# A change to a kernel

A Trainium2 kernel in raw Bass. Each change is traced through the code before it is run; then its result is given, and at the end why.

## The inputs

From the reference program:

~~~python
D_MODEL = 1024
BATCH = 1
SEQ = 256
DEPTH = 2
MIX_WIDTH = D_MODEL // 2
N_BRANCH = 3
A_HEAD_DIM = 64
A_HEADS = MIX_WIDTH // A_HEAD_DIM
A_WIDTH = A_HEADS * A_HEAD_DIM
A_RANK_W = 64
A_RANK_A = 64
A_RANK_G = 128
A_GN_EPS = 64e-5
B_KEY_DIM = 128
B_VAL_DIM = 128
B_HEADS = MIX_WIDTH // B_VAL_DIM
B_WIDTH = B_HEADS * B_VAL_DIM
B_CHUNK = 64
C_HEAD_DIM = 64
C_HEADS = MIX_WIDTH // C_HEAD_DIM
C_KV_HEADS = 2
C_WIDTH = C_HEADS * C_HEAD_DIM
IDX_HEADS = 4
IDX_DIM = C_HEAD_DIM
TOPK_MAX = 256
Q_BLOCK = 128
ROPE_THETA = 10000.0
D_FF = 2816
CONV_WIDTH = 3
NORM_EPS = 1e-6
A_COLS = 3 * A_WIDTH + A_RANK_W + A_RANK_A + A_RANK_G
B_COLS = 4 * B_WIDTH
C_COLS = C_WIDTH + 2 * C_KV_HEADS * C_HEAD_DIM + IDX_HEADS * IDX_DIM + IDX_DIM + IDX_HEADS
GATE_COLS = N_BRANCH * D_MODEL
IN_COLS = A_COLS + B_COLS + C_COLS + GATE_COLS
F32 = jnp.float32
FOX_HEADS = 8
FOX_HEAD_DIM = 64
MLA_HEADS = 8
MLA_Q_RANK = 256
MLA_KV_RANK = 128
MLA_NOPE_DIM = 64
MLA_ROPE_DIM = 32
def setup_inputs(seed=0):
    out = dict(first_inputs(seed))
    for name, value in second_inputs(seed + 1).items():
        if name != "x":
            out[name + "_2"] = value
    return out
def setup_inputs(seed=0):
    import zlib
    import numpy as np
    out = dict(_drawn_inputs(seed))
    spreads = {}
    factors = {'a_gn_g': 3.747,
     'a_gn_b': 3.289,
     'b_gn_g': 3.392,
     'b_gate_2': 2.734,
     'mla_q_norm_2': 4.513}
    for name, (base, spread) in spreads.items():
        noise = np.random.default_rng([zlib.crc32(name.encode()), seed]).standard_normal(out[name].shape)
        drawn = base * np.exp(spread * noise) if base else spread * noise
        out[name] = jnp.asarray(drawn.astype(out[name].dtype))
    for name, factor in factors.items():
        out[name] = (out[name] * factor).astype(out[name].dtype)
    return out
~~~

## The kernel

This version passes the check below. Parts that the changes do not touch are left out, as marked.

~~~python
from collections import namedtuple
from contextlib import ExitStack
import numpy as np
import concourse.bass as bass
from concourse import mybir
F32 = mybir.dt.float32
I32 = mybir.dt.int32
ALU = mybir.AluOpType
ACT = mybir.ActivationFunctionType
AX_X = mybir.AxisListType.X
P = 128
T = 256
NBLK = T // P
D = 1024
KT = D // P
DEPTH = 2
# ... lines 17 to 19 left out
HEADS = 8
# ... lines 21 to 32 left out
W_SCALE = 256.0
X_SCALE = 8.0
H_SCALE = 4.0
F16 = mybir.dt.float16
# ... lines 37 to 39 left out
PART_U = 1.0 / W_SCALE
# ... lines 41 to 43 left out
X_Q, X_K, X_V, X_F, X_CQ, X_CKV, X_KR, X_B, X_A, X_DQ, X_DK, X_DV, X_DZ = (
# ... lines 45 to 52 left out
    at, out = 0, {}
# ... lines 54 to 66 left out
GAINS = ([("%s_%d" % (name, l), KT) for name in ("mix1", "ffn1", "ffn2", "mix2", "ffn3")
          for l in range(DEPTH)] + [("fin1", KT), ("fin2", KT)])
CG, N_GAIN = columns(GAINS)
# ... lines 70 to 75 left out
GATE_JOBS = 12
# ... lines 77 to 124 left out
class Signals:
    def __init__(self, nc, ctx):
        self.nc, self.ctx, self.by_name, self.pool = nc, ctx, {}, []
# ... lines 128 to 134 left out
    def end(self):
        nums = sorted(s.num for s in self.by_name.values())
        assert nums == list(range(nums[0], nums[-1] + 1)), nums
        self.nc.all_engine_barrier(sems_to_clear=range(nums[0], nums[-1] + 1))
        self.by_name = {}
class Scoped:
    def __init__(self, sig, prefix):
        self.sig, self.prefix = sig, prefix
# ... lines 143 to 149 stand in the diff
    count = {}
    def say(ins, name):
        count[name] = count.get(name, 0) + 1
        ins.then_inc(sig(name), 1)
        eng.wait_ge(sig(name), count[name])
    def link(ins):
        say(ins, own)
    def need(name, n=1):
        eng.wait_ge(sig(name), n)
    return link, say, need
class Memory:
    def __init__(self, nc, ctx):
        def sb(name, shape, dt=F32):
            return ctx.enter_context(nc.sbuf_tensor(name, shape, dt))
# ... lines 164 to 167 left out
        self.scratch = sb("scratch", [P, 64 * 256])
        self.h = sb("residual", [P, KT, T])
        self.u_high = sb("normed_high", [P, KT, T], F16)
        self.u_low = sb("normed_low", [P, KT, T], F16)
        self.y = sb("branch_out", [P, 3 * MT_, T])
        self.par = sb("parameters", [P, N_PAR])
        self.gains = sb("norm_gains", [P, N_GAIN])
# ... lines 175 to 178 left out
        self.ps = ctx.enter_context(nc.psum_tensor("banks", [P, 8, 512], F32))
        self.gates = self.scratch[:, 40 * 256:64 * 256].rearrange("p (a t) -> p a t", t=T)
        self.beside_gates = self.scratch[:, 0:40 * 256]
    def c(self, name, width=P):
        return self.const[:, CC[name]:CC[name] + width]
    def c16(self, name):
        return self.c(name + "16", P // 2).bitcast(BF16)
class Cutter:
    def __init__(self, buffer):
        self.buffer, self.at = buffer, 0
# ... lines 189 to 198 left out
class Stream:
    def __init__(self, mem, pieces, full):
        self.mem, self.full, self.done = mem, full, {}
        self.at, self.jobs, self.source = [], [], []
        for dram, layer, jobs in pieces:
            self.at.append(len(self.jobs))
            self.jobs += jobs
            self.source += [(dram, layer, n) for n in range(len(jobs))]
    def load(self, sp, g):
        nk, n = self.jobs[g]
        dram, layer, at = self.source[g]
# ... lines 210 to 223 left out
    def high(self, act, nc, sig, g):
        self.arrived(act, g)
        if g - RING in self.done:
            act.wait_ge(*self.done[g - RING])
        nc.scalar.activation(self.part(self.mem.w_high, g), self.part(self.mem.ring, g), ACT.Copy,
                             scale=W_SCALE).then_inc(sig("highs"), 1)
    def low(self, dve, nc, sig, g, n):
        dve.wait_ge(sig("highs"), n + 1)
        nc.vector.scalar_tensor_tensor(out=self.part(self.mem.w_low, g),
                                       in0=self.part(self.mem.ring, g), scalar=W_SCALE,
                                       in1=self.part(self.mem.w_high, g), op0=ALU.mult,
                                       op1=ALU.subtract).then_inc(sig("lows"), 1)
    def weight(self, g, k, c0, m):
        n = self.jobs[g][1]
        at = slice(k * n + c0, k * n + c0 + m)
        return self.mem.w_high[:, g % RING, at], self.mem.w_low[:, g % RING, at]
def product(pe, out, weight, high, low, start, stop, skip=False):
    w_high, w_low = weight
    pe.matmul(out, w_high, high, start=start, stop=False, skip_group_check=skip)
    pe.matmul(out, w_high, low, start=False, stop=False, skip_group_check=skip)
    return pe.matmul(out, w_low, high, start=False, stop=stop, skip_group_check=skip)
def split(nc, act, dve, sig, x, high, low, scale, name, n):
    if act is not None:
        nc.scalar.activation(high, x, ACT.Copy, scale=scale).then_inc(sig(name + "_high"), 1)
# ... lines 248 to 252 left out
    still = mem.c("ident").bitcast(F16)
    for _ in range(count):
        pe.matmul(mem.ps[:, bank, 0:T], still[:, 0:P], still, start=True, stop=True)
def flat(ap):
    return ap.rearrange("p a t -> p (a t)")
class Norm:
    PIECES = ((0, 1), (1, 1), (2, 2), (4, 2), (6, 2))
    def __init__(self, mem, cut, sig, gain, ready, sums, spread, idle):
        self.mem, self.sig, self.ready = mem, sig, ready
        self.gain, self.sums, self.spread_bank = CG[gain], sums, spread
        self.idle_bank, self.summed = idle, 0
        self.u, self.scaled = cut(KT, T), cut(KT, T)
        self.stat, self.unread = cut(2), cut(1)
    def two(self, buffer, b):
        return buffer[:, 2 * b:2 * b + 2, :]
    def squares(self, act, nc, b):
# ... lines 269 to 276 left out
    def root(self, act, nc):
        act.wait_ge(self.sig("square_sums"), 1)
        nc.scalar.activation(self.stat.unsqueeze(2), self.mem.ps[:, self.sums:self.sums + 2, 0:1],
                             ACT.Sqrt, scale=1.0 / D, bias=self.mem.c("eps", 1)
                             ).then_inc(self.sig("root"), 1)
# ... lines 282 to 297 left out
    def sum_two(self, pe, b):
        assert b == self.summed
        self.summed += 1
        pe.wait_ge(self.sig("squares"), b + 1)
# ... lines 302 to 306 left out
        if b == 3:
            mm.then_inc(self.sig("square_sums"), 1)
    def sum(self, pe):
        for b in range(self.summed, 4):
            if b == 3:
                keep_clock(pe, self.mem, self.idle_bank, 8)
            self.sum_two(pe, b)
        keep_clock(pe, self.mem, self.idle_bank, 4)
    def spread(self, pe):
        pe.wait_ge(self.sig("inverse"), 1)
# ... lines 317 to 322 left out
    def inverse(self, dve, nc):
        dve.wait_ge(self.sig("root"), 1)
        nc.vector.reciprocal(self.stat, self.stat).then_inc(self.sig("inverse"), 1)
    def normed(self, dve, nc, k, n, out):
        dve.wait_ge(self.sig("gained"), k // 2 + 1)
        inverse = self.mem.ps[:, self.spread_bank, 0:T].unsqueeze(1).to_broadcast([P, n, T])
        nc.vector.tensor_tensor(out[:, k:k + n, :], self.scaled[:, k:k + n, :], inverse, ALU.mult
                                ).then_inc(self.sig("normed"), 1)
# ... lines 331 to 337 stand in the diff
    def gain_of(self, k):
        return self.mem.gains[:, self.gain + k:self.gain + k + 1]
    def two(self, buffer, b):
        return buffer[:, 2 * b:2 * b + 2, :]
    def raw_high(self, act, nc, b):
        self.ready(act, b)
        for k in (2 * b, 2 * b + 1):
            nc.scalar.activation(self.high_half[:, k, :], self.mem.h[:, k, :], ACT.Copy,
                                 scale=self.gain_of(k)).then_inc(self.sig("raw_high"), 1)
# ... lines 347 to 352 stand in the diff
            for high in highs:
                high(act)
        for b in range(4):
            self.raw_high(act, nc, b)
            if order == "between":
# ... lines 358 to 368 left out
    def raw_low(self, dve, nc, b):
        for k in (2 * b, 2 * b + 1):
            dve.wait_ge(self.sig("raw_high"), k + 1)
            nc.vector.scalar_tensor_tensor(out=self.low_half[:, k, :], in0=self.mem.h[:, k, :],
                                           scalar=self.gain_of(k), in1=self.high_half[:, k, :],
                                           op0=ALU.mult, op1=ALU.subtract
                                           ).then_inc(self.sig("raw_low"), 1)
    def add(self, pool, nc):
        link, say, need = linker(pool, self.sig, "pool_sums")
        first = self.two(self.wide, 0)
# ... lines 379 to 386 left out
    def sum(self, pe):
        pe.wait_ge(self.sig("totalled"), 1)
        for n in range(2):
            mm = pe.matmul(self.mem.ps[:, self.bank, 0:T], self.mem.c("ones"), self.total[:, n, :],
                           start=(n == 0), stop=(n == 1))
        mm.then_inc(self.sig("square_sums"), 1)
    def root(self, act, nc):
        act.wait_ge(self.sig("square_sums"), 1)
        nc.scalar.activation(self.inverse, self.mem.ps[:, self.bank, 0:T], ACT.Sqrt, scale=1.0 / D,
                             bias=self.mem.c("eps", 1)).then_inc(self.sig("root"), 1)
    def invert(self, dve, nc):
        dve.wait_ge(self.sig("root"), 1)
        nc.vector.reciprocal(self.inverse, self.inverse).then_inc(self.sig("inverse"), 1)
        dve.wait_ge(self.sig("inverse"), 1)
    def factor(self, n):
        return self.inverse.unsqueeze(1).to_broadcast([P, n, T])
    def scaled(self, pool, nc):
        pool.wait_ge(self.sig("inverse"), 1)
        for b in range(4):
            nc.gpsimd.tensor_tensor(self.two(self.wide, b), self.two(self.mem.h, b), self.factor(2),
                                    ALU.mult).then_inc(self.sig("scaled"), 1)
    def high(self, act, nc, b):
        act.wait_ge(self.sig("scaled"), b + 1)
        for k in (2 * b, 2 * b + 1):
            nc.scalar.activation(self.mem.u_high[:, k, :], self.wide[:, k, :], ACT.Copy,
                                 scale=self.gain_of(k)).then_inc(self.sig("u_high"), 1)
    def low(self, dve, nc, b):
        for k in (2 * b, 2 * b + 1):
            dve.wait_ge(self.sig("u_high"), k + 1)
            nc.vector.scalar_tensor_tensor(out=self.mem.u_low[:, k, :], in0=self.wide[:, k, :],
# ... lines 417 to 423 stand in the diff
    raw_high, raw_low = (halves[:, i * KT * T // 2:(i + 1) * KT * T // 2].bitcast(F16).rearrange(
        "p (k t) -> p k t", t=T) for i in range(2))
    norm = RawStart(mem, sig, gain, ready, bank, raw_high, raw_low)
    BANK_OF = [(0, 1, 3, 4)[i] if i < 4 else i % 2 for i in range(len(groups))]
# ... lines 428 to 431 left out
        stream.done[g] = (sig("tiles_done"), used[g])
    def early_low(dve, n):
        stream.low(dve, nc, sig, jobs[n], n)
    def raw_low_of(dve, b):
# ... lines 436 to 442 left out
        link, say, need = linker(dve, sig, "dve_ops")
        def leave(i):
            need("tiles_done", i + 1)
# ... lines 446 to 484 left out
        link, say, need = linker(act, sig, "act_ops")
        norm.enter(act, nc, [lambda act, g=g: stream.high(act, nc, sig, g) for g in jobs[:2]], order)
# ... lines 487 to 490 left out
            act.wait_ge(sig("tiles_done"), i + 1)
# ... lines 492 to 524 left out
    def bank_left(eng, i):
        if i < RAW_GROUPS:
            eng.wait_ge(sig("raw_out"), i + 1)
        else:
            eng.wait_ge(sig("bank_free"), i + 1 - (RAW_GROUPS if beside.keep is None else 0))
    def tensor(pe):
        def need(name, n=1):
            pe.wait_ge(sig(name), n)
        seen = 0
        for i, grp in enumerate(groups):
            before = [j for j in range(i) if BANK_OF[j] == BANK_OF[i]]
            if before:
                bank_left(pe, before[-1])
            order = ([(k, n) for k in range(KT) for n in range(len(grp))] if i == 0 else
# ... lines 539 to 550 left out
            mm.then_inc(sig("tiles_done"), 1)
            if i == sum_behind:
                if const_in is not None:
                    pe.wait_ge(const_in, 16)
                norm.sum(pe)
            for step in beside.tensor.get(i, ()):
                step(pe, need)
        for step in beside.tensor["end"]:
            step(pe, need)
    def pool(pl):
# ... lines 561 to 567 stand in the diff
    def __init__(self, mem, stream, tiles, banks, ahead, lows_ahead=0):
        self.mem, self.stream = mem, stream
        self.tiles, self.banks, self.ahead = tiles, banks, ahead
        self.lows_ahead = lows_ahead
        self.jobs = sorted({t[0] for t in tiles})
        self.done = {g: 1 + max(i for i, t in enumerate(tiles) if t[0] == g) for g in self.jobs}
        assert len(tiles) == len(banks)
# ... lines 575 to 581 left out
    def high(self, act, nc, sig, n):
        st, g = self.stream, self.jobs[n]
        st.arrived(act, g)
        if n >= RING:
            act.wait_ge(sig("fill_done"), self.done[g - RING])
        nc.scalar.activation(st.part(self.mem.w_high, g), st.part(self.mem.ring, g), ACT.Copy,
                             scale=W_SCALE).then_inc(sig("highs"), 1)
    def low(self, dve, nc, sig, n):
        st, g = self.stream, self.jobs[n]
        if n >= self.ahead:
            dve.wait_ge(sig("highs"), n - self.ahead + 1)
        nc.vector.scalar_tensor_tensor(out=st.part(self.mem.w_low, g), in0=st.part(self.mem.ring, g),
                                       scalar=W_SCALE, in1=st.part(self.mem.w_high, g),
                                       op0=ALU.mult, op1=ALU.subtract).then_inc(sig("lows"), 1)
# ... lines 596 to 598 left out
    def tensor(self, pe, sig, i):
        mem = self.mem
# ... lines 601 to 603 left out
        before = [t for t in range(i) if self.banks[t] == self.banks[i]]
        if before:
            pe.wait_ge(sig("fill_out"), before[-1] + 1)
# ... lines 607 to 614 left out
class Gates:
    def __init__(self, mem, stream, first, a, b, banks, plan, first_banks=()):
        self.mem, self.stream = mem, stream
        self.jobs = list(range(a, b))
        tiles, self.first = 2 * len(self.jobs), first
# ... lines 620 to 622 left out
    def bank(self, i):
# ... lines 624 to 633 left out
    def low(self, dve, nc, sig, n):
        self.stream.low(dve, nc, sig, self.first + self.jobs[n], n)
    def tensor(self, pe, sig, slot):
        mem = self.mem
        for i in self.slots[slot] if slot < len(self.slots) else ():
# ... lines 639 to 641 left out
            before = [t for t in range(i) if self.banks[t] == self.banks[i]]
# ... lines 643 to 664 left out
def merge_stage(nc, mem, sig, stream, first, bias, following):
    y_pair = mem.proj[:, 0:3 * MT_, :].bitcast(F16)
    m_pair = mem.proj[:, 3 * MT_:3 * MT_ + KT, :].bitcast(F16)
    cut = Cutter(mem.beside_gates)
# ... lines 669 to 672 left out
        stream.done[jobs[n]] = (sig("tiles_done"), 2 * (n + 1) if n < 6 else BR + n - 5)
    def high(act, n):
        stream.high(act, nc, sig, jobs[n])
# ... lines 676 to 710 left out
        link, say, need = linker(dve, sig, "dve_ops")
        def low(n):
            stream.low(dve, nc, sig, jobs[n], n)
# ... lines 714 to 726 left out
            need("tiles_done", i + 1)
# ... lines 728 to 746 left out
            need("tiles_done", BR + j + 1)
# ... lines 748 to 755 left out
    def tensor(pe):
        for i in range(BR):
# ... lines 758 to 769 left out
            mm.then_inc(sig("tiles_done"), 1)
        for j in range(WO):
# ... lines 772 to 775 left out
            order = ([(k, n) for k in range(KT) for n in range(2)] if j == 0 else
                     [(k, n) for n in range(2) for k in range(KT)])
            for k, n in order:
# ... lines 779 to 781 left out
                    pe.wait_ge(sig("m_low"), k // 2 + 1)
                mm = product(pe, mem.ps[:, j, n * T:(n + 1) * T],
                             stream.weight(jobs[6 + j], k, n * P, P), *pair(m_pair, k),
                             k == 0 and (n == 0 or j > 0), k == KT - 1, skip=(j == 0))
# ... lines 786 to 796 stand in the diff
    DOWN = PAIRS // 2
    jobs = list(range(first, first + PAIRS + DOWN))
    for n in range(len(jobs)):
        stream.done[jobs[n]] = ((sig("tiles_done"), n + 1) if n < len(jobs) - 1 else
                                (sig("down_done"), 4))
    def early_low(dve, n):
        low(dve, n)
    def raw_low(dve, b):
        norm.raw_low(dve, nc, b)
    def high(act, n):
# ... lines 807 to 814 stand in the diff
                sp.wait_ge(sig("hidden_low"), PAIRS)
                for load in loads:
                    load(sp).then_inc(sig("params"), 16)
            stream.load_next(sp, sig, first, n)
    def scalar(act):
        link, say, need = linker(act, sig, "act_ops")
        norm.enter(act, nc, [lambda act: high(act, 0), lambda act: high(act, 1)], order)
# ... lines 822 to 837 stand in the diff
                src = x[:, j % RB, 0, :]
            nc.scalar.activation(sg[:, j % RB, :], src, ACT.Silu).then_inc(sig("gate_silu"), 1)
        def hidden_high(j):
            need("hidden", j + 1)
# ... lines 842 to 898 stand in the diff
            say(nc.vector.scalar_tensor_tensor(out=h, in0=mem.ps[:, 4 + b, :],
                                               scalar=factor * PART_H, in1=h, op0=ALU.mult,
                                               op1=ALU.add), "residual")
            if b:
                following.raw_low(dve, b - 1)
        following.raw_low(dve, 3)
# ... lines 905 to 913 stand in the diff
                                    ).then_inc(sig("hidden"), 1)
# ... lines 915 to 935 stand in the diff
            pe.wait_ge(sig("hidden_low"), 2 * (i + 1))
            for o in range(KT):
                if i == DOWN - 1 and o == KT - 2:
                    following.sum_two(pe, 0)
# ... lines 940 to 943 left out
                                 x_of[:, T:2 * T], i == 0 and k == 0 and o % 2 == 0,
                                 i == DOWN - 1 and k == 1, skip=True)
                if i == DOWN - 1 and o % 2:
# ... lines 947 to 953 stand in the diff
        if store is not None:
            for b in range(4):
                sp.wait_ge(sig("normed"), b + 1)
# ... lines 957 to 976 left out
class Solver:
    def __init__(self, mem, mt, t, tt, x, c):
        self.mem, self.mt = mem, mt
        self.x = self.narrow(x)[0]
        self.t, spare = self.narrow(t)
# ... lines 982 to 989 left out
        mem, LV = self.mem, len(LEVELS)
# ... lines 991 to 1010 left out
    def halves(self, pe, bank, h, left, right):
        for at in (slice(0, HD), slice(HD, P)):
# ... lines 1013 to 1015 left out
    def tensor(self, pe, sig, n, beside={}):
        mem, LV = self.mem, len(LEVELS)
        low, high = slice(0, HD), slice(HD, P)
# ... lines 1019 to 1058 left out
    def scalar(self, act, nc, sig, n, beside={}):
        mem, LV = self.mem, len(LEVELS)
# ... lines 1061 to 1071 left out
    def vector(self, dve, nc, sig, n, link, say, beside={}):
        mem, LV = self.mem, len(LEVELS)
        low, high = slice(0, HD), slice(HD, P)
# ... lines 1075 to 1114 left out
    def __init__(self, mem, sig, wide, square, stat, heads, width, eps):
        self.mem, self.sig, self.wide, self.square = mem, sig, wide, square
        self.heads, self.width, self.eps = heads, width, eps
        self.total, self.spread = stat[:, 0:heads], stat[:, heads:2 * heads]
# ... lines 1119 to 1135 left out
    def root(self, act, nc, say, n):
        act.wait_ge(self.sig("variance"), n)
        say(nc.scalar.activation(self.spread, self.spread, ACT.Sqrt), "std")
    def scale(self, nc, link, say, need, n, src=None):
# ... lines 1140 to 1152 left out
        self.nc, self.mem, self.sig = nc, mem, sig
        cut = Cutter(mem.scratch)
# ... lines 1155 to 1178 left out
    def two(self, b):
        return self.mem.ps[:, b:b + 2, :].rearrange("p a (b t) -> p (a b) t", t=T)
# ... lines 1181 to 1221 left out
            link(V.tensor_tensor_scan(z[4][:, i, :], self.mem.c("ones", T), z[0][:, i, :], 0.0,
                                      ALU.mult, ALU.add))
# ... lines 1224 to 1255 left out
        link(V.scalar_tensor_tensor(out=ar.rearrange("p a q r t -> p (a q) r t")[:, :, 0, :],
                                    in0=q64(z[2]), scalar=-1.0, in1=q64(z[6]),
                                    op0=ALU.mult, op1=ALU.mult))
# ... lines 1259 to 1280 left out
        link(V.scalar_tensor_tensor(out=p_k[:, :, b1], in0=z[2][:, :, b1], scalar=-1.0,
                                    in1=z[4][:, :, b1], op0=ALU.mult, op1=ALU.mult))
# ... lines 1283 to 1303 left out
        say(A(flat(z[6]), flat(z[6]), ACT.Exp, scale=-KAPPA), "exps")
        say(A(flat(z[7]), flat(z[5]), ACT.Exp, scale=-KAPPA), "exps")
        say(A(flat(z[5]), flat(z[5]), ACT.Exp, scale=KAPPA), "exps")
# ... lines 1307 to 1316 left out
        for rows, weight, src, b in ((slice(0, HD), w_up_a_up, self.wa, 2),
                                     (slice(HD, P), w_up_a_up, self.wa, 4),
                                     (slice(0, P), g_up, self.gd, 6)):
# ... lines 1320 to 1340 left out
    def __init__(self, nc, mem, sig, t1, t2):
        self.nc, self.mem, self.sig, self.t1, self.t2 = nc, mem, sig, flat(t1), t2
        cut = Cutter(mem.small_w)
        self.key, self.cs = cut(MT_, T), cut(MT_, T)
        self.lb, self.lb_inv, self.lbt, self.still = cut(MT_), cut(MT_), cut(3, MT_), cut(1)
        self.f = mem.proj[:, B_F:B_F + MT_, :]
# ... lines 1347 to 1354 left out
        link(V.scalar_tensor_tensor(out=self.t1, in0=f, scalar=-1.0, in1=f, op0=ALU.mult, op1=ALU.max))
# ... lines 1356 to 1361 left out
        link(V.scalar_tensor_tensor(out=lb, in0=lbt[:, 2, :],
                                    scalar=self.mem.par[:, C1["layer"]:C1["layer"] + 1],
                                    in1=lbt[:, 0, :], op0=ALU.mult, op1=ALU.mult))
# ... lines 1365 to 1368 left out
        link(V.scalar_tensor_tensor(out=t1, in0=flat(self.f), scalar=0.0, in1=t1, op0=ALU.min,
                                    op1=ALU.subtract))
        link(V.tensor_tensor(t1, t1, flat(self.t2), ALU.add))
        for h in range(MT_):
            link(V.tensor_tensor_scan(self.cs[:, h, :], self.mem.c("ones", T),
                                      t1[:, h * T:(h + 1) * T], 0.0, ALU.mult, ALU.add))
# ... lines 1375 to 1384 left out
        link(A(self.t1, self.t1, ACT.Exp, scale=-1.0))
        link(A(t2, t2, ACT.Exp, scale=-1.0))
        say(A(self.t1, self.t1, ACT.Ln, bias=1.0), "log_terms")
# ... lines 1388 to 1392 left out
        say(A(flat(self.key), flat(self.f), ACT.Sigmoid, scale=-1.0), "forget_inverse")
# ... lines 1394 to 1437 left out
            def low(n):
                return lambda: fill.low(dve, nc, sig, n)
# ... lines 1440 to 1499 left out
            def high(n):
                return lambda: fill.high(act, nc, sig, n)
# ... lines 1502 to 1532 left out
            def need(name, n=1):
                pe.wait_ge(sig(name), n)
# ... lines 1535 to 1640 left out
    def flat(ap):
        return ap.rearrange("p a t -> p (a t)")
# ... lines 1643 to 1647 left out
    def two(b):
        return ps[:, b:b + 2, :].rearrange("p a (b t) -> p (a b) t", t=T)
# ... lines 1650 to 1736 left out
            def need(name, n=1):
                pe.wait_ge(sig(name), n)
# ... lines 1739 to 1936 left out
            def need(name, n=1):
                pe.wait_ge(sig(name), n)
# ... lines 1939 to 1962 left out
    def __init__(self, nc, mem, sig):
        self.nc, self.mem, self.sig = nc, mem, sig
        cut = Cutter(mem.scratch[:, 56 * 256:60 * 256])
        self.where, self.angle, self.turns, self.whole = (cut(T) for _ in range(4))
# ... lines 1967 to 2153 left out
            def need(name, n=1):
                pe.wait_ge(sig(name), n)
# ... lines 2156 to 2228 left out
    def two(self, b):
        return self.mem.ps[:, b:b + 2, :].rearrange("p a (b t) -> p (a b) t", t=T)
# ... lines 2231 to 2266 left out
    def silu(self, p, link, say, need):
        need("silu_gate", p + 1)
        x, conv = (flat(t[:, 2 * p:2 * p + 2, :]) for t in (self.x, self.conv))
        say(self.nc.vector.tensor_tensor(x, x, conv, ALU.mult), "activated")
# ... lines 2271 to 2431 left out
            def low(n):
                return lambda: fill.low(dve, nc, sig, n)
# ... lines 2434 to 2493 left out
            def high(n):
                return lambda: fill.high(act, nc, sig, n)
# ... lines 2496 to 2524 left out
            def need(name, n=1):
                pe.wait_ge(sig(name), n)
# ... lines 2527 to 2593 left out
DELTA_BANKS = (0, 1, 0, 0, 0, 1, 0, 1, 2, 3, 0, 1, 2, 3)
HGRN_SLOTS = (2,) + (1, 1, 0) * 2 + (1, 0, 0, 2, 1)
DSA_SLOTS = (4,) + (1, 0, 0) * 4
FOX_SLOTS = (1, 1, 0) * 4
# ... lines 2598 to 2604 stand in the diff
        def _(sp):
            for part in parts:
                part.sync(sp)
        @block.scalar
# ... lines 2609 to 2625 left out
def after_residual(sig):
    return lambda eng, b: eng.wait_ge(sig("residual"), b + 1)
def first_block(nc, mem, sig, stream, rwkv, xt, const, gains, pos, loads):
    p_sig = Scoped(sig, "project_")
# ... lines 2630 to 2633 left out
    def loaded_h(eng, b):
        eng.wait_ge(p_sig("h_in"), 16)
    def loaded_params(eng):
        eng.wait_ge(p_sig("params"), 16 * len(loads))
    project, early = project_stage(nc, mem, p_sig, stream, in_groups(0), 0, "mix1_0", loaded_h, 2,
                                   loaded_params, rwkv, AHEAD, 1, "after", 1, p_sig("const_in"))
    def sync(sp):
        sp.dma_start(mem.gains[:], gains).then_inc(p_sig("gains_in"), 16)
        sp.dma_start(mem.h[:], xt).then_inc(p_sig("h_in"), 16)
        stream.load(sp, 0)
        sp.dma_start(mem.const[:, 0:FIRST_CONST], const[:, 0:FIRST_CONST]
                     ).then_inc(p_sig("const_in"), 16)
# ... lines 2646 to 2652 left out
    def scalar(act):
        act.wait_ge(p_sig("gains_in"), 16)
    def vector(dve):
        dve.wait_ge(p_sig("gains_in"), 16)
# ... lines 2657 to 2660 left out
    def last_sync(sp):
        sp.wait_ge(p_sig("later_const_in"), 16)
    dense_block(nc, sig, stream, [Part(sync, scalar, vector, nothing_of, nothing_of), project,
                                  Part(last_sync, nothing_of, nothing_of, nothing_of, nothing_of)])
def hybrid_blocks(nc, w1, w2, par1, par2, small1, small2, gains, xt, const, pos, out):
    with ExitStack() as ctx:
        mem = Memory(nc, ctx)
        full = [ctx.enter_context(nc.semaphore("slot_full_%d" % i)) for i in range(RING)]
# ... lines 2669 to 2671 left out
        LOW_SPARE, SUMS_LOW, SUMS_HIGH, SUMS_IN = (2, 2, 1), 3, 4, 2
        conv = (C1["conv_w"], C1["conv_b"])
# ... lines 2674 to 2681 left out
        def scopes(*names):
            return [Scoped(sig, name + "_") for name in names]
# ... lines 2684 to 2689 left out
        def mixers2(layer, delta):
            delta_stage(nc, mem, sig, delta,
                        Filler(mem, stream, later_tiles_2(mem, at[2 + layer]), DELTA_BANKS, AHEAD))
            gates_at = at[2 + layer] + GATES_AT2
# ... lines 2694 to 2706 stand in the diff
        mixers1(0, rwkv)
        m_sig, f_sig, p_sig = scopes("merge", "ffn", "project")
        rwkv = Rwkv(nc, mem, p_sig)
        def late_params(eng):
            eng.wait_ge(f_sig("params"), 32)
        project, early = project_stage(nc, mem, p_sig, stream, in_groups(at[1]), at[1], "mix1_1",
                                     after_residual(f_sig), SUMS_IN, late_params, rwkv, AHEAD,
                                       1)
        ffn, early = ffn_stage(nc, mem, f_sig, stream, at[0] + FFN_AT1, "ffn1_0",
                                after_residual(m_sig), SUMS_HIGH, conv, 1.0, loads1(1), early)
# ... lines 2717 to 2735 stand in the diff
        ffn2, project, early = ffn_and_project2(1, g_sig, p_sig, after_residual(f_sig), SUMS_LOW, delta,
                                              [], late_params)
        ffn, early = ffn_stage(nc, mem, f_sig, stream, at[2] + FFN_AT2, "ffn3_0",
                                after_residual(m_sig), SUMS_HIGH, None, 0.5, loads2(1), early)
        merge = merge_stage(nc, mem, m_sig, stream, at[2] + GATES_AT2 + GATE_JOBS, C2["b_gate"], early)
        dense_block(nc, sig, stream, [merge, ffn, ffn2, project])
        mixers2(1, delta)
        m_sig, f_sig, n_sig = scopes("merge", "ffn", "final")
        final, final_sum = final_norm_stage(nc, mem, n_sig, "fin2", after_residual(f_sig), LOW_SPARE,
# ... lines 2745 to 2751 stand in the diff
    return mem
def cols_of(v):
    v = np.asarray(v)
    return v.reshape(-1, P).T
# ... lines 2756 to 2763 left out
def merge_jobs(branches, w_out):
    halves = [job_block(w, [(a, a + 512)]) for w in branches for a in (0, 512)]
# ... lines 2766 to 2769 left out
def pack_block1(i):
    w1 = np.zeros((DEPTH, len(JOBS1), P, SLOT), np.float32)
    par = np.zeros((DEPTH, P, N_PAR1), np.float32)
# ... lines 2773 to 2801 left out
def pack_block2(i):
    w2 = np.zeros((DEPTH, len(JOBS2), P, SLOT), np.float32)
    par = np.zeros((DEPTH, P, N_PAR2), np.float32)
# ... lines 2805 to 2858 left out
~~~

## The check

Each version is built for the chip and then run in the instruction-level simulator with its race detector on. The run must end, and the outputs must be finite and agree with the reference within bounds. A version can fail by a data race, a semaphore race, a deadlock, NaN or inf, wrong values, a read of memory that it has not written, or a refusal by the build. The simulator fills memory that was never written with NaN and refuses most reads of bytes that still belong to an earlier tile.

## Change 1, to the kernel above

~~~diff
--- before.py
+++ after.py
@@ -143,7 +143,7 @@
     def __call__(self, name):
         return self.sig(self.prefix + name)
 Part = namedtuple("Part", "sync scalar vector tensor pool")
-Early = namedtuple("Early", "low sum_two raw_low")
+Early = namedtuple("Early", "low sum_two raw_low prepare")
 def nothing_of(eng):
     return None
 def linker(eng, sig, own):
@@ -331,7 +331,7 @@
 class RawStart:
     def __init__(self, mem, sig, gain, ready, bank, high, low):
         self.mem, self.sig, self.ready, self.bank = mem, sig, ready, bank
-        self.gain, self.high_half, self.low_half = CG[gain], high, low
+        self.gain, self.high_half, self.low_half = gain and CG[gain], high, low
         self.total = mem.y[:, 0:2, :]
         self.inverse, self.unread = mem.y[:, 2, :], mem.y[:, 3, 0:1]
         self.wide = mem.scratch[:, 32 * T:40 * T].rearrange("p (a t) -> p a t", t=T)
@@ -347,6 +347,8 @@
     def square(self, nc, b):
         nc.scalar.activation(self.two(self.wide, b), self.two(self.mem.h, b), ACT.Square
                              ).then_inc(self.sig("squares"), 1)
+    def prepare(self, dve, nc):
+        return None
     def enter(self, act, nc, highs, order):
         nc.scalar.activation(self.unread, self.gain_of(0), ACT.Sqrt)
         if order == "before":
@@ -417,7 +419,89 @@
                                            scalar=self.gain_of(k), in1=self.mem.u_high[:, k, :],
                                            op0=ALU.mult, op1=ALU.subtract
                                            ).then_inc(self.sig("u_low"), 1)
+class TwoNorms(RawStart):
+    def __init__(self, mem, sig, first_gain, gain, ready, bank, high, low):
+        super().__init__(mem, sig, None, ready, bank, high, low)
+        self.first, self.second = CG[first_gain], CG[gain]
+        self.both, self.eps_square = mem.y[:, 3, 1:1 + KT], mem.y[:, 3, 9:10]
+        self.plain_total = mem.y[:, 4:6, :]
+        self.first_inverse = mem.y[:, 6, :]
+    def gain_of(self, k):
+        return self.both[:, k:k + 1]
+    def first_gain_of(self, k):
+        return self.mem.gains[:, self.first + k:self.first + k + 1]
+    def prepare(self, dve, nc):
+        gains, eps = self.mem.gains, self.mem.c("eps", 1)
+        nc.vector.tensor_tensor(self.both, gains[:, self.first:self.first + KT],
+                                gains[:, self.second:self.second + KT], ALU.mult
+                                ).then_inc(self.sig("gains_met"), 1)
+        nc.vector.tensor_tensor(self.eps_square, eps, eps, ALU.mult).then_inc(self.sig("gains_met"), 1)
+        dve.wait_ge(self.sig("gains_met"), 2)
+    def plain_square(self, nc, b):
+        nc.scalar.activation(self.two(self.plain, b), self.two(self.mem.h, b), ACT.Square
+                             ).then_inc(self.sig("plain_squares"), 1)
+    def gained_square(self, nc, b):
+        for k in (2 * b, 2 * b + 1):
+            ins = nc.scalar.activation(self.wide[:, k, :], self.mem.h[:, k, :], ACT.Square,
+                                       scale=self.first_gain_of(k))
+        ins.then_inc(self.sig("squares"), 1)
+    @property
+    def plain(self):
+        return self.mem.scratch[:, 40 * T:48 * T].rearrange("p (a t) -> p a t", t=T)
+    def enter(self, act, nc, highs, order):
+        assert order == "before"
+        act.wait_ge(self.sig("gains_met"), 2)
+        nc.scalar.activation(self.unread, self.mem.c("eps", 1), ACT.Sqrt)
+        for high in highs:
+            high(act)
+        for b in range(4):
+            self.raw_high(act, nc, b)
+            if b:
+                self.plain_square(nc, b - 1)
+                self.gained_square(nc, b - 1)
+        self.plain_square(nc, 3)
+        self.gained_square(nc, 3)
+    def add(self, pool, nc):
+        link, say, need = linker(pool, self.sig, "pool_sums")
+        def total(name, out, src, b):
+            need(name, b + 1)
+            return nc.gpsimd.tensor_tensor(flat(out), flat(self.two(src, 0) if b == 1 else out),
+                                           flat(self.two(src, b)), ALU.add)
+        for b in range(1, 4):
+            link(total("plain_squares", self.plain_total, self.plain, b))
+            ins = total("squares", self.total, self.wide, b)
+            if b == 3:
+                say(ins, "totalled")
+            else:
+                link(ins)
+    def sum(self, pe):
+        pe.wait_ge(self.sig("totalled"), 1)
+        eps = self.mem.c("eps", 1).to_broadcast([P, P])
+        for at, ones, total, first, last in (
+                (0, eps, self.plain_total, True, False), (0, self.mem.c("ones"), self.total, False, True),
+                (T, self.mem.c("ones"), self.plain_total, True, True)):
+            for n in range(2):
+                mm = pe.matmul(self.mem.ps[:, self.bank, at:at + T], ones, total[:, n, :],
+                               start=(first and n == 0), stop=(last and n == 1))
+        mm.then_inc(self.sig("square_sums"), 1)
+    def root(self, act, nc):
+        act.wait_ge(self.sig("square_sums"), 1)
+        nc.scalar.activation(self.inverse, self.mem.ps[:, self.bank, 0:T], ACT.Sqrt, scale=1.0 / D,
+                             bias=self.eps_square).then_inc(self.sig("root"), 1)
+        nc.scalar.activation(self.first_inverse, self.mem.ps[:, self.bank, T:2 * T], ACT.Sqrt,
+                             scale=1.0 / D, bias=self.mem.c("eps", 1)).then_inc(self.sig("first_root"), 1)
+    def invert_first(self, dve, nc):
+        dve.wait_ge(self.sig("first_root"), 1)
+        nc.vector.reciprocal(self.first_inverse, self.first_inverse
+                             ).then_inc(self.sig("first_inverse"), 1)
+    def normed_residual(self, dve, nc, k):
+        dve.wait_ge(self.sig("first_inverse"), 1)
+        h = self.mem.h[:, k, :]
+        nc.vector.scalar_tensor_tensor(out=h, in0=h, scalar=self.first_gain_of(k),
+                                       in1=self.first_inverse, op0=ALU.mult, op1=ALU.mult
+                                       ).then_inc(self.sig("normed"), 1)
 RAW_GROUPS = 4
+RAW_PAIRS = 5
 def project_stage(nc, mem, sig, stream, groups, first, gain, ready, bank, loaded, beside, ahead,
                   lows_ahead=0, order="before", sum_behind=0, const_in=None):
     halves = mem.y[:, 4:12, :].rearrange("p a t -> p (a t)")
@@ -561,7 +645,7 @@
         norm.add(pl, nc)
         norm.scaled(pl, nc)
     return (Part(sync, scalar, vector, tensor, pool),
-            Early(early_low, lambda pe, b: None, raw_low_of))
+            Early(early_low, lambda pe, b: None, raw_low_of, nothing_of))
 def tile_groups(spec):
     return [spec[i:i + 2] for i in range(0, len(spec), 2)]
 class Filler:
@@ -786,11 +870,19 @@
             mm.then_inc(sig("tiles_done"), 1)
     return Part(sync, scalar, vector, tensor, nothing_of)
 def ffn_stage(nc, mem, sig, stream, first, gain, ready, bank, conv, factor, loads, following,
-              order="between"):
+              order="between", first_gain=None):
     cut = Cutter(mem.scratch[:, 0:32 * T])
-    norm = RawStart(mem, sig, gain, ready, bank, mem.u_high, mem.u_low)
+    high_half, low_half = mem.u_high, mem.u_low
+    if conv:
+        halves = mem.y[:, 4:12, :].rearrange("p a t -> p (a t)")
+        high_half, low_half = (halves[:, i * KT * T // 2:(i + 1) * KT * T // 2].bitcast(F16).rearrange(
+            "p (k t) -> p k t", t=T) for i in range(2))
+    if first_gain is None:
+        norm = RawStart(mem, sig, gain, ready, bank, high_half, low_half)
+    else:
+        norm = TwoNorms(mem, sig, first_gain, gain, ready, bank, high_half, low_half)
     RB = 3
-    x, c, sg, hid = cut(RB, 2, T), cut(RB, 2, T), cut(RB, T), cut(RB, T)
+    x, c, sg, hid, scaled_taps = (cut(RB, 2, T), cut(RB, 2, T), cut(RB, T), cut(RB, T), cut(132))
     PAIRS = D_FF // P
     LAG = 2 if conv else 1
     hidden = mem.proj[:, 0:PAIRS, :].bitcast(F16)
@@ -807,8 +899,10 @@
         stream.high(act, nc, sig, jobs[n])
     def low(dve, n):
         stream.low(dve, nc, sig, jobs[n], n)
-    def half(j, n):
-        return mem.ps[:, j % 4, n * T:(n + 1) * T]
+    def half(j, n, a=0, b=T):
+        return mem.ps[:, j % 4, n * T + a:n * T + b]
+    def pair_of(j):
+        return mem.ps[:, j % 4, :].rearrange("p (n t) -> p n t", t=T)
     def sync(sp):
         for n in range(len(jobs)):
             if n == PAIRS + 4:
@@ -822,16 +916,20 @@
         high(act, 2)
         norm.root(act, nc)
         def tap_now(j):
-            need("pair_out", j + 1)
+            if j < RAW_PAIRS:
+                need("pair_out", j + 1)
+            else:
+                need("tiles_done", j + 1)
             for n in range(2):
-                col = conv[0] + 2 * 44 + j + 22 * n
+                col = 2 * 44 + j + 22 * n
                 b = conv[1] + j + 22 * n
-                ins = nc.scalar.activation(c[:, j % RB, n, :], x[:, j % RB, n, :], ACT.Identity,
-                                           bias=mem.par[:, b:b + 1], scale=mem.par[:, col:col + 1])
+                ins = nc.scalar.activation(c[:, j % RB, n, :], half(j, n), ACT.Identity,
+                                           bias=mem.par[:, b:b + 1],
+                                           scale=scaled_taps[:, col:col + 1])
             ins.then_inc(sig("tap_now"), 1)
         def silu(j):
             if conv:
-                need("convolved", j + 1)
+                need("gate_convolved", j + 1)
                 src = c[:, j % RB, 0, :]
             else:
                 need("pair_out", j + 1)
@@ -842,57 +940,84 @@
             split(nc, act, None, sig, hid[:, j % RB, :], hidden[:, j, 0:T], None, H_SCALE,
                   "hidden", j + 1)
         for j in range(PAIRS + LAG):
-            if j < PAIRS:
-                high(act, j + 3)
-                if conv:
-                    tap_now(j)
-            if 0 <= j - LAG + 1 < PAIRS:
-                silu(j - LAG + 1)
-            if j >= LAG:
-                hidden_high(j - LAG)
+            if conv:
+                if j < PAIRS:
+                    if j < RAW_PAIRS:
+                        high(act, j + 3)
+                        tap_now(j)
+                    else:
+                        tap_now(j)
+                        high(act, j + 3)
+                    if j in (1, 2):
+                        norm.high(act, nc, 2 * j - 2)
+                        norm.high(act, nc, 2 * j - 1)
+                    silu(j)
+                if j >= LAG:
+                    hidden_high(j - LAG)
+            else:
+                if j < PAIRS:
+                    high(act, j + 3)
+                    silu(j)
+                if j >= LAG:
+                    hidden_high(j - LAG)
         for n in range(PAIRS + 3, len(jobs)):
             high(act, n)
     def vector(dve):
         link, say, need = linker(dve, sig, "dve_ops")
+        if conv:
+            link(nc.vector.tensor_scalar(scaled_taps, mem.par[:, conv[0]:conv[0] + 132], PART_U, None,
+                                         ALU.mult))
         low(dve, 2)
         norm.invert(dve, nc)
         def pair_out(j):
             need("tiles_done", j + 1)
-            if not conv and j >= RB:
+            if conv:
+                say(nc.vector.tensor_tensor(pair_of(j), pair_of(j), norm.factor(2), ALU.mult),
+                    "pair_out")
+                return
+            if j >= RB:
                 need("hidden", j - RB + 1)
-            src = mem.ps[:, j % 4, :].rearrange("p (n t) -> p n t", t=T)
-            say(nc.vector.scalar_tensor_tensor(out=x[:, j % RB, :, :], in0=src, scalar=PART_U,
+            say(nc.vector.scalar_tensor_tensor(out=x[:, j % RB, :, :], in0=pair_of(j), scalar=PART_U,
                                                in1=norm.factor(2), op0=ALU.mult, op1=ALU.mult),
                 "pair_out")
+        def tap(j, lag, n):
+            col = (2 - lag) * 44 + j + 22 * n
+            return nc.vector.scalar_tensor_tensor(
+                out=c[:, j % RB, n, lag:T], in0=half(j, n, 0, T - lag),
+                scalar=scaled_taps[:, col:col + 1], in1=c[:, j % RB, n, lag:T],
+                op0=ALU.mult, op1=ALU.add)
         def taps(j):
             need("tap_now", j + 1)
-            for n in range(2):
-                for lag in (1, 2):
-                    col = conv[0] + (2 - lag) * 44 + j + 22 * n
-                    ins = nc.vector.scalar_tensor_tensor(
-                        out=c[:, j % RB, n, lag:T], in0=x[:, j % RB, n, 0:T - lag],
-                        scalar=mem.par[:, col:col + 1], in1=c[:, j % RB, n, lag:T],
-                        op0=ALU.mult, op1=ALU.add)
-                    if (n, lag) == (1, 2):
-                        say(ins, "convolved")
-                    else:
-                        link(ins)
+            link(tap(j, 1, 0))
+            say(tap(j, 2, 0), "gate_convolved")
+            link(tap(j, 1, 1))
+            say(tap(j, 2, 1), "convolved")
         def hidden_low(j):
             split(nc, None, dve, sig, hid[:, j % RB, :], hidden[:, j, 0:T],
                   hidden[:, j, T:2 * T], H_SCALE, "hidden", j + 1)
         for j in range(PAIRS + LAG):
             if j < PAIRS:
-                pair_out(j)
-            if conv and 1 <= j <= PAIRS:
-                taps(j - 1)
-            if j < PAIRS:
+                if not conv or j < RAW_PAIRS:
+                    pair_out(j)
+                if conv:
+                    taps(j)
                 low(dve, j + 3)
+                if conv and j in (1, 2):
+                    norm.low(dve, nc, 2 * j - 2)
+                    norm.low(dve, nc, 2 * j - 1)
             if j >= LAG:
                 hidden_low(j - LAG)
+            if first_gain is not None and j == 4:
+                norm.invert_first(dve, nc)
+            if first_gain is not None and 5 <= j < 5 + KT:
+                norm.normed_residual(dve, nc, j - 5)
         for n in range(PAIRS + 3, len(jobs)):
             low(dve, n)
         need("tiles_done", len(jobs) - 2)
         following.low(dve, 0)
+        following.prepare(dve)
+        if first_gain is not None:
+            need("normed", KT)
         for b in range(4):
             need("down_done", b + 1)
             h = flat(mem.h[:, 2 * b:2 * b + 2, :])
@@ -905,9 +1030,15 @@
         following.low(dve, 1)
     def pool(pl):
         norm.add(pl, nc)
+        if conv:
+            norm.scaled(pl, nc)
         for j in range(PAIRS):
             pl.wait_ge(sig("gate_silu"), j + 1)
-            if j >= RB:
+            if conv:
+                pl.wait_ge(sig("convolved"), j + 1)
+                if j:
+                    pl.wait_ge(sig("hidden_low"), j)
+            elif j >= RB:
                 pl.wait_ge(sig("hidden_low"), j - RB + 1)
             src = (c if conv else x)[:, j % RB, 1, :]
             nc.gpsimd.tensor_tensor(hid[:, j % RB, :], sg[:, j % RB, :], src, ALU.mult
@@ -915,21 +1046,25 @@
     def tensor(pe):
         for j in range(PAIRS):
             if j >= 4:
-                pe.wait_ge(sig("pair_out"), j - 3)
-            elif j == bank:
-                pe.wait_ge(sig("root"), 1)
+                pe.wait_ge(sig("convolved" if conv else "pair_out"), j - 3)
             pe.wait_ge(sig("lows"), j + 1)
             order = ([(k, n) for k in range(KT) for n in range(2)] if j == 0 else
                      [(k, n) for n in range(2) for k in range(KT)])
+            normed = conv and j >= RAW_PAIRS
             for k, n in order:
                 if j == 0 and n == 0:
                     pe.wait_ge(sig("raw_low"), k + 1)
+                if normed and j == RAW_PAIRS and n == 0:
+                    pe.wait_ge(sig("u_low"), k + 1)
+                high_of, low_of = (mem.u_high, mem.u_low) if normed else (high_half, low_half)
                 mm = product(pe, half(j, n), stream.weight(jobs[j], k, n * P, P),
-                             mem.u_high[:, k, :], mem.u_low[:, k, :],
+                             high_of[:, k, :], low_of[:, k, :],
                              k == 0 and (n == 0 or j > 0), k == KT - 1, skip=(j == 0))
             mm.then_inc(sig("tiles_done"), 1)
             if j == 0:
                 norm.sum(pe)
+        if first_gain is not None:
+            pe.wait_ge(sig("first_root"), 1)
         for i in range(DOWN):
             n = PAIRS + i
             pe.wait_ge(sig("lows"), n + 1)
@@ -947,7 +1082,8 @@
                     mm.then_inc(sig("down_done"), 1)
             if i < DOWN - 1:
                 mm.then_inc(sig("tiles_done"), 1)
-    return Part(sync, scalar, vector, tensor, pool), Early(early_low, lambda pe, b: None, raw_low)
+    return Part(sync, scalar, vector, tensor, pool), Early(early_low, lambda pe, b: None, raw_low,
+                                                      lambda dve: norm.prepare(dve, nc))
 def final_norm_stage(nc, mem, sig, gain, ready, spare, following, store=None):
     norm = Norm(mem, Cutter(mem.scratch), sig, gain, ready, *spare)
     def sync(sp):
@@ -2598,7 +2734,7 @@
 MLA_SLOTS = (1, 1) + (1, 0) * 8
 def no_low(dve, n):
     return None
-NONE_EARLY = Early(no_low, lambda pe, b: None, lambda dve, b: None)
+NONE_EARLY = Early(no_low, lambda pe, b: None, lambda dve, b: None, nothing_of)
 def dense_block(nc, sig, stream, parts):
     with nc.Block() as block:
         @block.sync
@@ -2694,13 +2830,13 @@
             fox_stage(nc, mem, sig, Gates(mem, stream, gates_at, 3, 7, (2, 7), FOX_SLOTS))
             mla_stage(nc, mem, sig,
                       Gates(mem, stream, gates_at, 7, GATE_JOBS, (2, 7), MLA_SLOTS, (3, 3)))
-        def ffn_and_project2(layer, f_sig, p_sig, ready, spare, delta, loads, loaded):
+        def ffn_and_project2(layer, f_sig, p_sig, ready, spare, delta, loads, loaded, fin=None):
             base = at[2 + layer]
             project, early = project_stage(nc, mem, p_sig, stream, in_groups_2(base), base + IN_AT2,
                                          "mix2_%d" % layer, after_residual(f_sig), SUMS_IN, loaded,
                                          delta, AHEAD)
             ffn, early = ffn_stage(nc, mem, f_sig, stream, base, "ffn2_%d" % layer, ready, spare,
-                                    None, 0.5, loads, early, "before")
+                                    None, 0.5, loads, early, "before", fin)
             return ffn, project, early
         rwkv = Rwkv(nc, mem, Scoped(sig, "project_"))
         first_block(nc, mem, sig, stream, rwkv, xt, const, gains, pos, loads1(0))
@@ -2717,19 +2853,15 @@
         merge = merge_stage(nc, mem, m_sig, stream, at[0] + GATES_AT1 + GATE_JOBS, None, early)
         dense_block(nc, sig, stream, [merge, ffn, project])
         mixers1(1, rwkv)
-        m_sig, f_sig, n_sig, g_sig, p_sig = scopes("merge", "ffn", "final", "ffn2", "project")
+        m_sig, f_sig, g_sig, p_sig = scopes("merge", "ffn", "ffn2", "project")
         delta = Delta(nc, mem, p_sig)
-        def final_ready(eng, b):
-            eng.wait_ge(n_sig("normed"), b + 1)
-        ffn2, project, early = ffn_and_project2(0, g_sig, p_sig, final_ready, SUMS_HIGH, delta, [],
-                                              late_params)
-        final, final_sum = final_norm_stage(nc, mem, n_sig, "fin1", after_residual(f_sig), LOW_SPARE,
-                                            early)
+        ffn2, project, early = ffn_and_project2(0, g_sig, p_sig, after_residual(f_sig), SUMS_HIGH,
+                                              delta, [], late_params, "fin1")
         ffn, early = ffn_stage(nc, mem, f_sig, stream, at[1] + FFN_AT1, "ffn1_1",
                                 after_residual(m_sig), SUMS_HIGH, conv, 1.0, loads2(0),
-                               Early(no_low, final_sum, lambda dve, b: None))
+                               early)
         merge = merge_stage(nc, mem, m_sig, stream, at[1] + GATES_AT1 + GATE_JOBS, None, early)
-        dense_block(nc, sig, stream, [merge, ffn, final, ffn2, project])
+        dense_block(nc, sig, stream, [merge, ffn, ffn2, project])
         mixers2(0, delta)
         m_sig, f_sig, g_sig, p_sig = scopes("merge", "ffn", "ffn2", "project")
         delta = Delta(nc, mem, p_sig)
@@ -2745,7 +2877,7 @@
                                             NONE_EARLY, out)
         ffn, early = ffn_stage(nc, mem, f_sig, stream, at[3] + FFN_AT2, "ffn3_1",
                                 after_residual(m_sig), SUMS_HIGH, None, 0.5, [],
-                               Early(no_low, final_sum, lambda dve, b: None))
+                               Early(no_low, final_sum, lambda dve, b: None, nothing_of))
         merge = merge_stage(nc, mem, m_sig, stream, at[3] + GATES_AT2 + GATE_JOBS, C2["b_gate"], early)
         dense_block(nc, sig, stream, [merge, ffn, final])
         nc.all_engine_barrier(sems_to_clear=range(full[0].num, full[-1].num + 1))
~~~

### Trace

1. Hunks in order.
 - `Early` gains a `prepare` field. `RawStart` accepts `gain=None` and has an empty `prepare`.
 - New class `TwoNorms` uses `mem.y[:, 3, 1:10]`, `mem.y[:, 4:7, :]`, scratch columns 40T to 48T, both halves of one PSUM bank, and the semaphores `gains_met`, `plain_squares`, `squares`, `first_root`, `first_inverse` and `normed`.
 - `project_stage` returns `nothing_of` as its `prepare`.
 - `ffn_stage` with `conv`: raw halves move to `mem.y[:, 4:12]`. Pairs 0 to 4 are scaled in PSUM, and pairs 5 to 21 use `u_high`/`u_low` after `norm.scaled`. Taps read PSUM with `scaled_taps`, and the waits change (`gate_convolved`, `convolved`).
 - `ffn_stage` with `first_gain`: `TwoNorms`, `invert_first`, `normed_residual` and a `normed` wait; with or without it, the DVE part gains `following.prepare(dve)`.
 - The PE loses `elif j == bank: pe.wait_ge(sig("root"), 1)` and gains a `first_root` wait before the down loop.
 - The block for layer 1 drops the `final` part. `ffn1_1` now gets `early` of `ffn2_0` as its `following`, with `fin1` as first gain.

2. Space in `ffn_stage`: `x` 6T, `c` 6T, `sg` 3T, `hid` 3T make 18T, plus 132 columns, inside the 32T cut. Operands are legal: `pair_out` has one PSUM input and one SBUF input and writes fp32. `tap` has `half` in PSUM and `c` in SBUF. The Pool only touches SBUF. `scaled_taps` is written under `link` at the head of `vector`. The ACT reads it after `pair_out` 1, a later DVE completion, so it is written first.

3. Does the removed `root` wait expose bank 3 for `ffn2` of layer 1 (`SUMS_LOW` = 3)? Tile 3 writes bank 3 after `pe.wait_ge(sig("lows"), 4)`. The fourth `lows` is `low(dve, 3)`, issued at j = 0 after `norm.invert`, which does `dve.wait_ge(self.sig("root"), 1)`. So `lows` at 4 implies that root has read the bank. With `SUMS_HIGH` = 4 the down tiles wait on `hidden_low`, which lies behind `inverse`.

4. Convolution path in `ffn1_0`, which runs earlier.
 - j = 0: PE tile 0 reads the `mem.y` halves after `raw_low` 1 to 8, then does `norm.sum`. The DVE does `invert`, `pair_out(0)` in place in bank 0, then waits `tap_now` 1. The ACT waits `pair_out` 1 and writes `c[0]`. Four taps follow, `convolved` = 1, then `low(3)`.
 - j = 1: ACT does `high(4)`, `tap_now(1)`, `norm.high` 0 and 1 (waiting on `scaled`, which needs only `inverse`), then `silu(1)` on `gate_convolved` 2. The DVE does `taps(1)`, `low(4)`, and `norm.low` on `u_high`. No cycle appears.
 - j = 5: PE waits `convolved` 2, `lows` 6 and `u_low` 1 to 8. The eight `u_low` come at DVE trips 1 and 2. ACT `tap_now(5)` waits `tiles_done` 6.
 - Reuse: `tap_now(j)` writes `c[j % 3]`. At trip j-1, `hidden_high(j-3)` waited `hidden` j-2, so the Pool has read slot j-3. The Pool writes `hid` after `hidden_low` j, behind all earlier reads of that slot.
 - j = 21, the last: bank 1 is taken after `convolved` 18, so tile 17 is fully read by taps.

5. The two-norm formula: r1·r2 = 1/sqrt(mean((h g1)²) + eps·(mean h² + eps)). In `sum`, bank columns 0 to T receive eps times the plain total and ones times the gained total. The root adds `eps_square`. The formula agrees. The second group's `start` clears bits over the bank, but the first group has already ended and its data stays, as the Trainium skill's PSUM page states.

6. `normed_residual` rewrites `h` at trips 5 to 12 after `first_inverse`, which follows all squares and `raw_high` reads on the ACT. The residual waits `need("normed", KT)`, eight increments for eight k. `raw_low` reads of `h` are earlier on the same queue, and tile 0 had to see them before `norm.sum`. These accesses are ordered.

7. `gains_met`: who increments it, and when is it first needed? The only increments are in `TwoNorms.prepare`, two on the DVE. The only call is `following.prepare(dve)` in the preceding `ffn_stage.vector`, that of `ffn1_1`. The waiter is `TwoNorms.enter` on the ACT, whose first lines are `assert order == "before"`, then `act.wait_ge(self.sig("gains_met"), 2)`. Only afterwards comes `for high in highs: high(act)`. What stands before `prepare` on the DVE?

8. The DVE lines of `ffn1_1` read, in order: `need("tiles_done", len(jobs) - 2)`, `following.low(dve, 0)`, `following.prepare(dve)`. Here `following` is the `Early` of `ffn2_0`, whose `low` is `early_low`, then `low(dve, n)`, then `stream.low(dve, nc, sig, jobs[n], n)`. With n = 0 that begins `dve.wait_ge(sig("highs"), n + 1)`, so `ffn2_highs` must reach 1.

9. Who raises `ffn2_highs`? `stream.high` called with that stage's `sig`, on the ACT, first from `highs` inside `norm.enter(act, nc, [lambda act: high(act, 0), ...], order)`. `Scoped` prefixes the name, so `ffn_highs` of `ffn1_1` does not count toward it.
 - DVE: waits `ffn2_highs` >= 1 while the value is 0, and has not yet issued the two `gains_met` multiplies.
 - ACT: finishes `ffn1_1`'s scalar part, enters `ffn2_0`, and waits `ffn2_gains_met` >= 2 while the value is 0. It has not yet issued `high(0)`.
 Each queue waits on an instruction that stands behind the other's wait. Could another printed call satisfy either? `prepare` of plain `RawStart` returns None and belongs to other stages. `TwoNorms.root`, `add` and `sum` do not touch `gains_met`.

10. Can the DVE pass its wait out of order? A wait sits in the engine's own instruction stream, and the Trainium skill calls the VectorE and ScalarE queues strict FIFO. The multiplies cannot move ahead of it, nor can `high` pass the ACT's wait. The remaining engines follow: the DVE never reaches `residual` of `ffn1_1`, so the Pool of `ffn2_0` waits on squares and the PE on `lows`.

11. Weighing: the two earlier blocks trace cleanly in the printed lines. The layer-1 block stops on every schedule at the cycle `ffn2_highs` against `ffn2_gains_met`, before any output is written. No build refusal was found, and the unprinted lines do not call `prepare` as far as the diff shows. The forecast is a deadlock: the simulator should stop with the DVE at `following.low(dve, 0)` and the ACT at the `gains_met` wait.

Verdict before the run: it deadlocks (chance of passing: 3 in 100).

### Result

The version deadlocked.

~~~text
DeadlockException: Deadlock detected!
simulate(): machine quiescent with 10 timeline(s) still parked — deadlock:
  Core 0: ACT waits for PL, PL waits for ACT.
  Core 0: ACT is stuck at I-13001 (Activation, kernel.py:454): signal_32 (Sem135) is 0 and must be >= 2. PL I-19638 (TensorTensor, kernel.py:1143) would add 1, but comes 78 instructions after I-14450, where PL is stuck; 51 more instructions would add to it.
  Core 0: PL is stuck at I-14450 (TensorTensor, kernel.py:468): signal_36 (Sem139) is 0 and must be >= 2. ACT I-13014 (Activation, kernel.py:441) would add 1, but comes 9 instructions after I-13001, where ACT is stuck; 26 more instructions would add to it.
  Core 0: SP is stuck at I-12581 (DMACopy, kernel.py:210): signal_10 (Sem113) is 0 and must be >= 1. ACT I-19508 (Activation, kernel.py:2642) would add 1, but comes 267 instructions after I-13001, where ACT is stuck; 106 more instructions would add to it.
  Core 0: PE is stuck at I-16721 (EventSemaphore, just before kernel.py:242): signal_10 (Sem113) is 0 and must be >= 1. ACT I-19508 (Activation, kernel.py:2642) would add 1, but comes 267 instructions after I-13001, where ACT is stuck; 106 more instructions wo
~~~

## Trying a fix

Steps 7 to 9 found this cycle. ACT's `kernel.py:454`, `signal_32` at 0 of 2, is the `gains_met` wait. The message is cut before any DVE line. A repair must issue `prepare` before `following.low(dve, 0)`; this placement leaves `high` untouched.

~~~diff
--- before.py
+++ after.py
@@ -1015,6 +1015,6 @@
             low(dve, n)
         need("tiles_done", len(jobs) - 2)
+        following.prepare(dve)
         following.low(dve, 0)
-        following.prepare(dve)
         if first_gain is not None:
             need("normed", KT)
~~~

With `prepare` first, its two multiplies need only the gains and `eps`, so `gains_met` reaches 2, the ACT issues `high(0)`, and `following.low(dve, 0)` can pass. The columns `mem.y[:, 3, 1:10]` are unused by `ffn1_1` in the printed lines, and no count or space total changes. The risk is a race or wrong value in the `TwoNorms` path, which has never run past its entry; steps 5 and 6 found it sound. Chance of passing: 85 in 100.

The patched version passed the check.

The pass confirms that swapping the two lines ends the cycle, and that nothing behind it fails this check; the patched version was not run on a chip. It cures the fault. "Steps 7 to 9 found this cycle" says more than the printed message does: it pairs the ACT with the Pool and names a Pool instruction for `signal_32`. In the printed code only `prepare`, on the DVE, raises `gains_met`, so the DVE half of the cycle rests on the code and on the swap that ended it. "A repair must issue `prepare` before `following.low(dve, 0)`" is too strong: in `TwoNorms.enter`, the `gains_met` wait could instead stand after the loop over `highs`, which reads no `both` (not run).

## Why change 1 failed

The rule comes from the code: a wait must not precede, on its own queue, the increment that its supplier needs. Before the change, `enter` with order "before", as `ffn2_0` has it, had no wait ahead of its `highs`, and the `following` of `ffn1_1` had `no_low`. The Trainium skill's PSUM page calls the ScalarE and VectorE queues strict FIFO, so a chip would hang too (not run).

The trace in hindsight. The forecast was right, and by the real cause. Steps 8 and 9 decided it.

Step 10's "so" is wrong, though the waits it names are real. The ACT stops at its `gains_met` wait before it comes to any wait for `residual`, and that holds the Pool in `add`. The PE's `lows` wait needs `following.low(dve, 0)`, which stands before the residual on the DVE.

Step 3's closure holds in the code, and the patched version passed without the removed `root` wait.

Step 4's claim that `hidden_low` lies "behind all earlier reads" of `hid` rests partly on left-out lines of `split`. The convolution path of step 4 and the arithmetic of step 5 are in keeping with the pass.

To carry over. When a change adds a setup step on one engine that another engine's stage entry waits for, list every wait ahead of that setup on its own queue, and check that none needs, directly or through another engine, an increment issued after that entry wait.
